# A change to a kernel

A Trainium2 kernel in Tile for eight cores. Each change is traced through the code before it is run; then its result is given, and at the end why.

## The inputs

From the reference program:

~~~python
D_MODEL = 2048
BATCH = 1
SEQ = 256
DEPTH = 1
GRID_W = 64
MEM_LEN = 256
Q_BLOCK = 128
ROPE_THETA = 10000.0
A_HEADS = 8
A_KV_HEADS = 2
A_GROUP = A_HEADS // A_KV_HEADS
A_HEAD_DIM = 128
A_WIDTH = A_HEADS * A_HEAD_DIM
B_HEADS = 8
B_Q_RANK = 512
B_KV_RANK = 512
B_NOPE = 128
B_ROPE = 64
B_V = 128
B_WIDTH = B_HEADS * B_V
MIX_WIDTH = A_WIDTH + B_WIDTH
COLS_QA = A_HEADS * A_HEAD_DIM
COLS_KA = A_KV_HEADS * A_HEAD_DIM
COLS_VA = A_KV_HEADS * A_HEAD_DIM
COLS_CQ = B_Q_RANK
COLS_CKV = B_KV_RANK
COLS_KR = B_ROPE
IN_COLS = COLS_QA + COLS_KA + COLS_VA + COLS_CQ + COLS_CKV + COLS_KR
SPLITS = (COLS_QA,
          COLS_QA + COLS_KA,
          COLS_QA + COLS_KA + COLS_VA,
          COLS_QA + COLS_KA + COLS_VA + COLS_CQ,
          COLS_QA + COLS_KA + COLS_VA + COLS_CQ + COLS_CKV)
MEM_HEADS = 4
MEM_HEAD_DIM = 128
MEM_WIDTH = MEM_HEADS * MEM_HEAD_DIM
D_FF = 4 * D_MODEL
ALPHA = (2.0 * DEPTH) ** 0.25
BETA = (8.0 * DEPTH) ** -0.25
LN_EPS = 1e-5
def setup_float32(seed: int = 0) -> dict:
    key = jax.random.key(0)
    ks = jax.random.split(key, 24)
    f32 = jnp.float32
    def w(k, fan_in, fan_out, scale=1.0):
        return jax.random.normal(k, (DEPTH, fan_in, fan_out), f32) * (fan_in ** -0.5) * scale
    def gain(k, n):
        return 1.0 + 0.02 * jax.random.normal(k, (DEPTH, n), f32)
    def bias(k, n):
        return 0.02 * jax.random.normal(k, (DEPTH, n), f32)
    return {
        "x": jax.random.normal(ks[0], (BATCH, SEQ, D_MODEL), f32),
        "mem": jax.random.normal(ks[1], (BATCH, MEM_LEN, D_MODEL), f32),
        "w_in": w(ks[2], D_MODEL, IN_COLS),
        "g_qa": gain(ks[3], A_HEAD_DIM),
        "g_ka": gain(ks[4], A_HEAD_DIM),
        "g_cq": gain(ks[5], B_Q_RANK),
        "w_uq": w(ks[6], B_Q_RANK, B_HEADS * (B_NOPE + B_ROPE)),
        "g_ckv": gain(ks[7], B_KV_RANK),
        "w_ukv": w(ks[8], B_KV_RANK, B_HEADS * (B_NOPE + B_V)),
        "w_out": w(ks[9], MIX_WIDTH, D_MODEL, BETA),
        "ln1_g": gain(ks[10], D_MODEL),
        "ln1_b": bias(ks[11], D_MODEL),
        "mem_ln_g": gain(ks[12], D_MODEL),
        "mem_ln_b": bias(ks[13], D_MODEL),
        "w_q_mem": w(ks[14], D_MODEL, MEM_WIDTH),
        "w_kv_mem": w(ks[15], D_MODEL, 2 * MEM_WIDTH),
        "w_o_mem": w(ks[16], MEM_WIDTH, D_MODEL, BETA),
        "ln2_g": gain(ks[17], D_MODEL),
        "ln2_b": bias(ks[18], D_MODEL),
        "w_mlp_in": w(ks[19], D_MODEL, D_FF, BETA),
        "w_mlp_out": w(ks[20], D_FF, D_MODEL, BETA),
        "ln3_g": gain(ks[21], D_MODEL),
        "ln3_b": bias(ks[22], D_MODEL),
    }
def setup_float32(seed=0):
    import zlib
    import numpy as np
    out = dict(_drawn_inputs(seed))
    spreads = {}
    factors = {'g_qa': 8.0,
     'g_ka': 8.0,
     'g_cq': 8.0,
     'g_ckv': 8.0,
     'ln1_g': 2.848,
     'ln1_b': 2.895,
     'mem_ln_g': 8.0,
     'mem_ln_b': 26.151,
     'ln2_g': 7.607,
     'ln2_b': 7.651,
     'ln3_g': 7.657,
     'ln3_b': 7.822}
    for name, (base, spread) in spreads.items():
        noise = np.random.default_rng([zlib.crc32(name.encode()), seed]).standard_normal(out[name].shape)
        drawn = base * np.exp(spread * noise) if base else spread * noise
        out[name] = __import__('jax').numpy.asarray(drawn.astype(out[name].dtype))
    for name, factor in factors.items():
        out[name] = (out[name] * factor).astype(out[name].dtype)
    return out
def setup_inputs():
    return {k: jnp.asarray(v).astype(jnp.bfloat16) for k, v in setup_float32(0).items()}
~~~

## The kernel

This version passes the check below.

~~~python
import math
from contextlib import ExitStack
import numpy as np
from concourse import mybir, bass
BF = mybir.dt.bfloat16
F32 = mybir.dt.float32
FR = mybir.dt.float32r
F16 = mybir.dt.float16
A = mybir.AluOpType
AF = mybir.ActivationFunctionType
AX = mybir.AxisListType
ALPHA = 2.0 ** 0.25
def input_shard_spec():
    r = ("core_a", "core_b", "hbm")
    return {
        "mem": (None, r, None),
        "w_uq": (None, None, r),
        "w_ukv": (None, None, r),
        "w_kv_mem": (None, None, r),
        "w_mlp_in": (None, None, r),
        "w_mlp_out": (None, r, None),
    }
def _consts():
    def table(rot, fn, signed):
        q = rot // 4
        f = (10000.0 ** (-np.arange(q, dtype=np.float32) / q)).astype(np.float32)
        t = np.zeros((rot, 64), np.float32)
        t[:rot // 2, :4] = np.repeat(fn(np.arange(4, dtype=np.float32)[None] * f[:, None]), 2, 0)
        col = np.arange(64, dtype=np.float32).reshape(2, 2, 16).transpose(1, 0, 2).reshape(64)
        t[rot // 2:] = np.repeat(fn(col[None] * f[:, None]), 2, 0)
        if signed:
            t[0::2] *= -1
        return t
    trig = np.concatenate([table(128, np.cos, False), table(128, np.sin, True),
                           np.concatenate([table(64, np.cos, False), table(64, np.sin, True)], 0)], 1)
    p = np.arange(128)
    ident = np.eye(128)
    perm = (p[:, None] == (p[None, :] ^ 1)) * 1.0
    dup = ((p[:, None] % 64) == (p[None, :] % 64)) * 1.0
    blk = ((p[:, None] % 32) == (p[None, :] % 32)) * (1.0 / 2048)
    m = np.arange(32)
    sel = [((p[:, None] % 16) == (m[None, :] % 16)) * ((m[None, :] // 16) == t) for t in range(2)]
    order = ((p[None, :] % 64 // 16) * 32 + p[None, :] // 64 * 16 + p[None, :] % 16 == p[:, None]) * 1.0
    return trig.astype(np.float32), np.concatenate([ident, perm, dup, blk] + sel + [order], 1)
def kernel(tc, ins, outs):
    nc = tc.nc
    G = [list(range(8))]
    out = outs[0][0]
    import ml_dtypes
    trig_np, cf_np = _consts()
    selj_np = (np.arange(4)[:, None] == np.arange(128)[None] // 32).astype(ml_dtypes.bfloat16)
    selj_d = nc.inline_tensor(selj_np, name="selj_c")
    m = np.arange(32)
    own_np = np.stack([np.concatenate([(np.arange(128)[:, None] == 32 * (c % 4) + m[None]) * (a == c // 4) for a in range(2)], 1) for c in range(8)]).astype(ml_dtypes.bfloat16)
    grp_np = np.repeat(np.arange(8)[:, None] // 4 == np.arange(2), 128, 0).astype(ml_dtypes.bfloat16)
    own_d = nc.inline_tensor(np.concatenate([own_np.reshape(1024, 64), grp_np], 1), name="own_c")
    trig_d = nc.inline_tensor(trig_np, name="trig_c")
    cf_d = nc.inline_tensor(cf_np.astype(ml_dtypes.bfloat16), name="cf_c")
    v, s, g, pe = nc.vector, nc.scalar, nc.gpsimd, nc.tensor
    nc.scalar.preload_act_table_set("natural_log_exp_and_others")
    with tc.manual_schedule(), tc.tile_pool(name="sb", bufs=1) as P, tc.tile_pool(name="ps", bufs=8, space=bass.MemoryType.PSUM) as PS:
        def T(shape, dt, name, tag=None, bufs=None):
            kw = {}
            if tag:
                kw["tag"] = tag
            if bufs:
                kw["bufs"] = bufs
            return P.tile(shape, dt, name=name, **kw)
        def psum(shape, dt, name):
            return PS.tile(shape, dt, name=name, tag="b")
        dma = nc.sync.dma_start
        pending = []
        def gate(inst):
            pending[:] = [inst]
        def load(dst, src):
            i = dma(dst, src)
            if pending:
                tc.add_manual_dep(i.ins, pending[0].ins.name, mybir.DependencyInfo(mybir.DependencyClass.Sync, mybir.DependencyReason.DATA), reason="send first")
                pending.clear()
            return i
        def kview(src):
            return src.rearrange("(k p) c -> p k c", p=128)
        def xload(q):
            load(x_sb[:, :, q * 512:(q + 1) * 512], ins["x"][0, :, q * 512:(q + 1) * 512].rearrange("(t p) c -> p t c", p=128))
        cT = T([128, 8, 256], FR, "cT", "G8", 2)
        mT = T([128, 8, 512], F16, "mT", "G8", 2)
        kvT = T([128, 8, 256], F16, "kvT")
        recv = [T([128, 2048], F16, f"recv{t}", f"rc{t}") for t in range(2)]
        early = T([128, 8192], FR, "early", "w1", 1)
        kvp = early[0:64, 0:2048].rearrange("p (r f) -> p r f", r=8)
        psel = early[0:64, 2048:3072].rearrange("p (b i d) -> p b i d", b=2, i=4)
        ex = ExitStack()
        cc = ex.enter_context(tc.collective(replica_groups=G, shared_outs=[cT[:], mT[:], kvT[:], recv[0][:], recv[1][:], kvp], sems=7))
        def send(cc, i, dst, src, after=None, **pat):
            cc.remote_dma_broadcast_einops(dst, src, remote_sem=cc.sems[i], **pat)
            if after is not None:
                tc.add_manual_dep(cc.last_trigger.ins, after.ins.name, mybir.DependencyInfo(mybir.DependencyClass.Sync, mybir.DependencyReason.DATA), reason="turn")
            cc.wait_inc(cc.sems[i], 16, acquire=[dst])
        AG = dict(repeat="R p f -> S p R f")
        A2A = dict(rearrange="R (S p) f -> S (R p) f")
        x_sb = T([128, 2, 2048], BF, "x_sb", "L8", 6)
        xload(0)
        cf = T([128, 704], BF, "cf")
        load(cf[:], cf_d[:])
        for q in range(1, 4):
            xload(q)
        idb, selb, order = cf[:, 0:128], cf[:, 512:576], cf[:, 576:704]
        pid = nc.sync.partition_id()
        xT = T([128, 16, 256], BF, "xT", "L8", 6)
        win1 = T([128, 2, 16, 128], BF, "win1", "L8", 6)
        wkvp = T([128, 16, 64], BF, "wkvp")
        def wslice(dst, off, n):
            load(dst, kview(ins["w_in"][0, :, bass.ds(off, n)]))
        for kh in range(2):
            load(win1[:, 0, 8 * kh:8 * kh + 8], kview(ins["w_in"][0, 1024 * kh:1024 * kh + 1024, bass.ds(pid * 128 + 1536, 128)]))
        selj = T([4, 128], BF, "selj")
        load(selj[:], selj_d[:])
        vecs = {}
        LNV = ["mem_ln", "ln1", "ln2", "ln3"]
        def load_vec(i):
            vecs[i] = T([4, 2, 512], BF, f"vecs{i}", "vecs", 3)
            for e, sfx in enumerate("gb"):
                load(vecs[i][:, e, :], ins[LNV[i] + "_" + sfx][0].rearrange("(j f) -> j f", j=4))
        load_vec(0)
        load_vec(1)
        gv = T([128, 8], BF, "gv")
        gv2 = T([128, 2], BF, "gv2")
        with nc.allow_non_contiguous_dma("small vectors"):
            load(gv[:, 0:4], ins["g_cq"][0].rearrange("(k p) -> p k", p=128))
            load(gv[:, 4:8], ins["g_ckv"][0].rearrange("(k p) -> p k", p=128))
        wkr = T([128, 16, 128], BF, "wkr", "kr4")
        load(wkr[:, :, 0:64], kview(ins["w_in"][0, :, 2560:2624]))
        wuq_b = T([128, 4, 256], BF, "wuq_b")
        load(wuq_b[:, :, 0:192], kview(ins["w_uq"][0]))
        wukv_b = T([128, 4, 256], BF, "wukv_b")
        load(wukv_b[:], kview(ins["w_ukv"][0]))
        trs = T([128, 192], F32, "trs")
        load(trs[:], trig_d[:])
        wz = T([128, 512], BF, "wz")
        g.memset(wz[:], 0.0)
        onesf = T([128, 128], F32, "onesf")
        g.memset(onesf[:], 1.0)
        ones = T([128, 128], FR, "ones")
        g.tensor_copy(ones[:], onesf[:])
        eps = T([128, 4], F32, "eps")
        g.memset(eps[:, 0:1], 1e-6)
        g.memset(eps[:, 1:2], 1e-5)
        g.memset(eps[:, 2:3], -0.5 * math.log(128.0))
        g.memset(eps[:, 3:4], -0.5 * math.log(192.0))
        def warm(n):
            pw = psum([128, 512], F32, "pw")
            for _ in range(n):
                pe.matmul(pw[:], lhsT=wz[:, 0:128], rhs=wz[:], start=True, stop=True)
        mats = T([128, 512], F32, "mats")
        g.tensor_copy(mats[:], cf[:, 0:512])
        idf, permf, dupf, blkf = [mats[:, 128 * i:128 * i + 128] for i in range(4)]
        idr = T([128, 128], FR, "idr")
        g.tensor_copy(idr[:], idf)
        permr = T([128, 128], FR, "permr")
        g.tensor_copy(permr[:], permf)
        idh = T([128, 128], F16, "idh")
        g.tensor_copy(idh[:], idb)
        selh = T([128, 64], F16, "selh")
        g.tensor_copy(selh[:], selb)
        ida = T([128, 128], FR, "ida")
        g.tensor_scalar(ida[:], idb, ALPHA, None, A.mult)
        warm(8)
        for kb in range(4):
            pt = psum([128, 4, 256], BF, "pt_x")
            for k4 in range(4):
                k = kb * 4 + k4
                for t in range(2):
                    pe.transpose(pt[:, k4].rearrange("p (t a c) -> p a t c", t=2, a=2)[:, t], x_sb[:, t, k * 128:(k + 1) * 128], order)
            v.tensor_copy(xT[:, kb * 4:kb * 4 + 2], pt[:, 0:2])
            s.activation(xT[:, kb * 4 + 2:kb * 4 + 4], pt[:, 2:4], AF.Copy)
        warm(5)
        def projT(w, name):
            p = psum([128, 256], F32, name)
            for k in range(16):
                pe.matmul(p[:], lhsT=w[:, k, :], rhs=xT[:, k, :], start=(k == 0), stop=(k == 15))
            return p
        pc = projT(win1[:, 0], "pc")
        c_own = T([128, 256], FR, "c_own")
        c_done = v.tensor_copy(c_own[:], pc[:])
        send(cc, 0, cT[:], c_own[:], **AG)
        for e in range(2):
            g.tensor_copy(wuq_b[:, :, 192 + e:256:2], wuq_b[:, :, 129 - e:192:2])
        trig = T([128, 3, 2, 4, 32], F32, "trig")
        def expand(i, p0, p1, rows):
            src = trs[p0:p1, 64 * i:64 * i + 64]
            for t in range(2):
                if rows:
                    r_ = src[:, 0:4].rearrange("p (r o) -> p r o", o=1).to_broadcast([p1 - p0, 4, 32])
                else:
                    r_ = src[:, 32 * t:32 * t + 32].rearrange("p (o c) -> p o c", o=1).to_broadcast([p1 - p0, 4, 32])
                g.tensor_copy(trig[p0:p1, i, t], r_)
        for q in range(4):
            expand(2, 32 * q, 32 * q + 32, q % 2 == 0)
        for i in range(2):
            expand(i, 0, 64, True)
            expand(i, 64, 128, False)
        cosa, sina, csb = [trig[:, i].rearrange("p t r c -> p (t r c)") for i in range(3)]
        def bcast_ln(i):
            t_ = T([128, 2, 512], BF, f"lnv{i}", "lnv", 3)
            for e in range(2):
                pb = psum([128, 512], F32, "pb")
                pe.matmul(pb[:], lhsT=selj[:], rhs=vecs[i][:, e, :], start=True, stop=True)
                s.activation(t_[:, e], pb[:], AF.Copy)
            return t_
        lnm = bcast_ln(0)
        for e in range(2):
            v.tensor_copy(wkr[:, :, 64 + e:128:2], wkr[:, :, 1 - e:64:2])
        gvf = T([128, 8], F32, "gvf")
        v.tensor_copy(gvf[:], gv[:])
        wuq, wukv = [early[:, 3072 + 1024 * i:4096 + 1024 * i].rearrange("p (k c) -> p k c", k=4) for i in range(2)]
        for k in range(4):
            s.activation(wukv[:, k], wukv_b[:, k], AF.Copy, scale=gvf[:, 4 + k:5 + k])
            v.tensor_scalar(wuq[:, k], wuq_b[:, k], gvf[:, k:k + 1], None, A.mult)
        gate(c_done)
        own = T([128, 66], BF, "own")
        load(own[:], own_d[bass.ds(pid * 128, 128), :])
        with nc.allow_non_contiguous_dma("small vectors"):
            load(gv2[:, 0:1], ins["g_qa"][0].rearrange("(p o) -> p o", o=1))
            load(gv2[:, 1:2], ins["g_ka"][0].rearrange("(p o) -> p o", o=1))
        mem_l = T([128, 512], BF, "mem_l")
        for j in range(4):
            load(mem_l[32 * j:32 * j + 32, :], ins["mem"][0, :, j * 512:(j + 1) * 512])
        wslice(wkvp[:], pid * 64 + 1024, 64)
        wslice(win1[:, 1], pid * 128, 128)
        wout = T([128, 2, 2048], BF, "wout")
        def load_wout(i):
            load(wout[:, i], ins["w_out"][0, bass.ds(pid * 128 + 1024 * i, 128), :])
        load_wout(1)
        load_vec(2)
        gvq = T([128, 2], F32, "gvq")
        g.tensor_copy(gvq[:], gv2[:])
        grpm = T([128, 2], F32, "grpm")
        g.tensor_copy(grpm[:], own[:, 64:66])
        for b in range(2):
            g.tensor_copy(psel[:, b].rearrange("p i d -> p (i d)"), wz[0:64, :])
        for i in range(4):
            g.tensor_scalar(psel[:, :, i, 64 * (i % 2):64 * (i % 2) + 64], mats[0:64, 0:256].rearrange("p (b d) -> p b d", b=2)[:, :, 0:64], grpm[0:64, i // 2:i // 2 + 1], None, A.mult)
        lms = T([128, 2], F32, "lms")
        def rstd(dst, src, n, ec, scale=None):
            s.activation(dst, src, AF.Ln, bias=eps[:, ec:ec + 1], scale=1.0 / n)
            s.activation(dst, dst, AF.Exp, scale=-0.5, bias=0.0 if scale is None else eps[:, scale:scale + 1])
        warm(4)
        pkr = projT(wkr, "pkr")
        ln1 = bcast_ln(1)
        def layernorm(y, gb, dst, nm):
            st = T([128, 2, 2], F32, nm + "st")
            jk = T([128, 256], F32, "junk", "lnn", 2)
            for h in range(2):
                v.tensor_reduce(st[:, h, 0:1], y[h], AX.X, A.add)
                s.activation(jk[:], y[1 - h], AF.Square, accum_out=st[:, 1 - h, 1:2])
            pm = psum([128, 2, 2], F32, nm + "pm")
            pe.matmul(pm[:].rearrange("p h c -> p (h c)"), lhsT=blkf, rhs=st[:].rearrange("p h c -> p (h c)"), start=True, stop=True)
            ms = T([128, 2], F32, nm + "ms")
            v.tensor_reduce(ms[:], pm[:].rearrange("p h c -> p c h"), AX.X, A.add)
            nv = T([128, 1], F32, nm + "nv")
            v.scalar_tensor_tensor(nv[:], ms[:, 0:1], ms[:, 0:1], ms[:, 1:2], A.mult, A.subtract)
            r = T([128, 1], F32, nm + "r")
            s.activation(r[:], nv[:], AF.Ln, bias=eps[:, 1:2], scale=-1.0)
            s.activation(r[:], r[:], AF.Exp, scale=-0.5)
            ns = []
            for h in range(2):
                n = T([128, 256], F32, nm + "n", "lnn", 2)
                v.scalar_tensor_tensor(n[:], y[h], ms[:, 0:1], gb[:, 0, 256 * h:256 * h + 256], A.subtract, A.mult)
                ns.append(n)
            for h in range(2):
                n = ns[h]
                v.scalar_tensor_tensor(dst[h], n[:], r[:], gb[:, 1, 256 * h:256 * h + 256], A.mult, A.add)
        def transpose4(src, dsts, ident, strided=False):
            cols = src[:, :].rearrange("p (f m) -> p m f" if strided else "p (m f) -> p m f", m=4)
            done = []
            for h in range(2):
                pt = psum([128, 2, 128], src.dtype, "pt4")
                for m in range(2):
                    pe.transpose(pt[:, m], cols[:, 2 * h + m], ident)
                if h == 1:
                    done.append(v.tensor_copy(dsts[h], pt[:]))
                else:
                    done.append(s.activation(dsts[h], pt[:], AF.Copy))
            return done
        sqc = [T([128, 4, 256], FR, f"sqc{i}", f"pa{i}") for i in range(2)]
        s.activation(sqc[1][:], cT[:, 4:8], AF.Square)
        v.tensor_tensor(sqc[0][:], cT[:, 0:4], cT[:, 0:4], A.mult)
        krc = T([128, 256], F32, "krc", "c1", 1)
        v.tensor_tensor(krc[:], pkr[:], csb, A.mult)
        def up(w, c0, base, name):
            p = psum([128, 256], F32, name)
            for k in range(4):
                pe.matmul(p[:], lhsT=w[:, k, c0:c0 + 128], rhs=cT[:, base + k, :], start=(k == 0), stop=(k == 3))
            return p
        pkn = up(wukv, 0, 4, "pkn")
        pqn = up(wuq, 0, 0, "pqn")
        pqr = up(wuq, 128, 0, "pqr")
        pssk = psum([128, 256], F32, "pssk")
        for k in range(4):
            pe.matmul(pssk[:], lhsT=ones[:], rhs=sqc[1][:, k, :], start=(k == 0), stop=(k == 3))
        pkd = psum([128, 256], F32, "pkd")
        pe.matmul(pkd[:], lhsT=dupf, rhs=krc[:], start=True, stop=True)
        pssq = psum([128, 4], F32, "pssq")
        for t in range(2):
            for k in range(4):
                pe.matmul(pssq[:, 2 * t:2 * t + 2], lhsT=sqc[0][:, k, t * 128:(t + 1) * 128], rhs=ones[:, 0:2], start=(k == 0), stop=(k == 3))
        rkB = T([128, 256], F32, "rkB")
        rstd(rkB[:], pssk[:], 512.0, 0)
        krd = T([128, 256], FR, "krd")
        s.activation(krd[:], pkd[:], AF.Copy)
        qn = T([128, 256], FR, "qn", "qn", 1)
        v.tensor_copy(qn[:], pqn[:])
        qr = T([128, 256], FR, "qr")
        v.tensor_tensor(qr[:], pqr[:], csb, A.mult)
        kn = T([128, 256], FR, "kn", "kn", 1)
        v.tensor_tensor(kn[:], pkn[:], rkB[:], A.mult)
        rqB = T([128, 4], F32, "rqB")
        rstd(rqB[:], pssq[:], 512.0, 0, 3)
        plm = psum([128, 2], F32, "plm")
        lmu = T([128, 2], F32, "lmu")
        lmv = T([128, 1], F32, "lmv")
        vT = T([128, 256], F16, "vT")
        jkm = T([128, 512], F32, "junkm", "yy", 1)
        pkvp = psum([64, 256], F32, "pkvp")
        def proj_kv(ks):
            for k in ks:
                pe.matmul(pkvp[:], lhsT=wkvp[:, k, :], rhs=xT[:, k, :], start=(k == 0), stop=(k == 15))
        proj_kv(range(8))
        scB = psum([128, 2, 256], F32, "scB")
        for t in range(2):
            pe.matmul(scB[:, t], lhsT=qn[:, t * 128:(t + 1) * 128], rhs=kn[:], start=True, stop=False)
            pe.matmul(scB[:, t], lhsT=qr[:, t * 128:(t + 1) * 128], rhs=krd[:], start=False, stop=True)
        proj_kv(range(8, 16))
        s.activation(jkm[:], mem_l[:], AF.Copy, accum_out=lms[:, 0:1])
        s.activation(jkm[:], mem_l[:], AF.Square, accum_out=lms[:, 1:2])
        kvp_own = T([64, 256], FR, "kvp_own")
        kvp_done = s.activation(kvp_own[:], pkvp[:], AF.Copy)
        send(cc, 6, kvp, kvp_own[:], **AG)
        gate(kvp_done)
        load_wout(0)
        load_vec(3)
        wkm = T([128, 16, 128], BF, "wkm", "kr4")
        load(wkm[:].rearrange("p (j m) c -> p j m c", j=4), ins["w_kv_mem"][0].rearrange("(j p m) c -> p j m c", j=4, m=4))
        wqm = [T([128, 8, 512], BF, f"wqm{h}", "L8", 6) for h in range(2)]
        def load_wqm(h, q):
            r0 = 1024 * h + 512 * q
            load(wqm[h][:, 4 * q:4 * q + 4], kview(ins["w_q_mem"][0, r0:r0 + 512]))
        load_wqm(0, 0)
        load_wqm(0, 1)
        pvb = up(wukv, 128, 4, "pvb")
        pe.matmul(plm[:], lhsT=blkf, rhs=lms[:], start=True, stop=True)
        def softmax(sc, rq, nm, extra=None):
            mx = T([128, 2], F32, nm + "mx")
            v.tensor_reduce(mx[:], sc[:], AX.X, A.max)
            nb = T([128, 2], F32, nm + "nb")
            v.scalar_tensor_tensor(nb[:], mx[:], -1.0, rq[:, 0:4:2], A.mult, A.mult)
            if extra is not None:
                extra()
            e = T([128, 2, 256], F16, nm + "e")
            sm = T([128, 2], F32, nm + "sm")
            for t in range(2):
                s.activation(e[:, t], sc[:, t], AF.Exp, bias=nb[:, t:t + 1], scale=rq[:, 2 * t:2 * t + 1], accum_out=sm[:, t:t + 1])
            return e, sm
        def normalise(e, sm, nm):
            rs = T([128, 2], F32, nm + "rs")
            dg = T([128, 2, 128], F16, nm + "dg")
            for t in range(2):
                v.reciprocal(rs[:, t:t + 1], sm[:, t:t + 1])
                v.tensor_scalar(dg[:, t], idh[:], rs[:, t:t + 1], None, A.mult)
            return e, dg
        held = {}
        def attend(pr, vt, oT, nm, late=False):
            e, dg = pr
            ptp = psum([128, 2, 256], F32, nm + "ptp")
            for t in range(2):
                for sb in range(2):
                    pe.matmul(ptp[:, sb, t * 128:(t + 1) * 128], lhsT=e[:, t, sb * 128:(sb + 1) * 128], rhs=dg[:, t], start=True, stop=True)
            pT = T([128, 2, 256], F16, nm + "pT", "smt", 1)
            v.tensor_copy(pT[:], ptp[:])
            held[nm] = (pT, vt, oT)
            if not late:
                attend_out(nm)
        def attend_out(nm):
            pT, vt, oT = held[nm]
            po = psum([128, 256], F32, nm + "po")
            for sb in range(2):
                pe.matmul(po[:], lhsT=vt[:, sb, :], rhs=pT[:, sb, :], start=(sb == 0), stop=(sb == 1))
            s.activation(oT, po[:], AF.Copy)
        def scale_v():
            v.tensor_tensor(vT[:], pvb[:], rkB[:], A.mult)
        eB, smB = softmax(scB, rqB, "B", scale_v)
        prB = normalise(eB, smB, "B")
        pvt = psum([128, 2, 128], F16, "pvt")
        for t in range(2):
            pe.transpose(pvt[:, t], vT[:, t * 128:(t + 1) * 128], idh[:])
        vB = T([128, 2, 128], F16, "vB")
        s.activation(vB[:], pvt[:], AF.Copy)
        pgs = psum([128, 2], F32, "pgs")
        pe.matmul(pgs[:], lhsT=permf, rhs=gvq[:], start=True, stop=True)
        gvs = T([128, 2], F32, "gvs")
        v.tensor_copy(gvs[:], pgs[:])
        pq = projT(win1[:, 1], "pq")
        s.activation(lmu[:], plm[:], AF.Copy)
        g.tensor_tensor(lmv[:], lmu[:, 0:1], lmu[:, 0:1], A.mult)
        g.tensor_tensor(lmv[:], lmu[:, 1:2], lmv[:], A.subtract)
        lmr = T([128, 1], F32, "lmr")
        s.activation(lmr[:], lmv[:], AF.Ln, bias=eps[:, 1:2])
        s.activation(lmr[:], lmr[:], AF.Exp, scale=-0.5)
        lmb = T([128, 1], F32, "lmb")
        g.tensor_scalar(lmb[:], lmu[:, 0:1], lmr[:], -1.0, A.mult, A.mult)
        mn = T([128, 512], F32, "mn", "yy", 1)
        s.activation(mn[:], mem_l[:], AF.Identity, scale=lmr[:], bias=lmb[:])
        g.tensor_tensor(mn[:], mn[:], lnm[:, 0], A.mult)
        g.tensor_tensor(mn[:], mn[:], lnm[:, 1], A.add)
        oT = T([128, 2, 256], F16, "oT")
        def turned(p, gains, col, tab, name):
            a = T([128, 256], F32, name)
            v.scalar_tensor_tensor(a[:], p[:], gains[:, col:col + 1], tab, A.mult, A.mult)
            return a
        def squared(p, name):
            sq = T([128, 256], FR, name + "_sq")
            s.activation(sq[:], p[:], AF.Square)
            return sq
        qraw = T([128, 256], FR, "qraw", "qn", 1)
        s.activation(qraw[:], pq[:], AF.Copy)
        qsq = squared(pq, "qa")
        def pick(b, base, name):
            p = psum([128, 256], F32, name)
            for i in range(4):
                pe.matmul(p[:], lhsT=psel[:, b, i], rhs=kvp[:, base + i], start=(i == 0), stop=(i == 3))
            return p
        q1 = turned(pq, gvq, 0, cosa, "q1")
        pk = pick(0, 0, "pk")
        ksq = squared(pk, "ka")
        ksw = pick(1, 0, "ksw")
        kss = psum([128, 256], F32, "kss")
        pe.matmul(kss[:], lhsT=ones[:], rhs=ksq[:], start=True, stop=True)
        qsw = psum([128, 256], F32, "qsw")
        pe.matmul(qsw[:], lhsT=permr[:], rhs=qraw[:], start=True, stop=True)
        qss = psum([128, 256], F32, "qss")
        for t in range(2):
            pe.matmul(qss[:, 2 * t:2 * t + 2], lhsT=qsq[:, t * 128:(t + 1) * 128], rhs=ones[:, 0:2], start=True, stop=True)
        pvT = pick(0, 4, "pvT")
        k1 = turned(pk, gvq, 1, cosa, "k1")
        k2 = turned(ksw, gvs, 1, sina, "k2")
        g.tensor_tensor(k1[:], k1[:], k2[:], A.add)
        q2 = turned(qsw, gvs, 0, sina, "q2")
        rk = T([128, 256], F32, "rkA", "qn2", 1)
        rstd(rk[:], kss[:], 128.0, 0)
        qA = T([128, 256], FR, "qA")
        v.tensor_tensor(qA[:], q1[:], q2[:], A.add)
        kA = T([128, 256], FR, "kA", "kn", 1)
        v.tensor_tensor(kA[:], k1[:], rk[:], A.mult)
        rqA = T([128, 4], F32, "rqA")
        rstd(rqA[:], qss[:, 0:4], 128.0, 0, 2)
        vTA = T([128, 256], F16, "vTA")
        s.activation(vTA[:], pvT[:], AF.Copy)
        mT_own = T([128, 4, 128], F16, "mT_own", "xto", 1)
        transpose4(mn, [mT_own[:, 0:2], mT_own[:, 2:4]], idf, strided=True)
        send(cc, 1, mT[:], mT_own[:].rearrange("p a b -> p (a b)"), **AG)
        pvA = psum([128, 2, 128], F16, "pvA")
        for t in range(2):
            pe.transpose(pvA[:, t], vTA[:, t * 128:(t + 1) * 128], idh[:])
        px = psum([128, 512], F32, "px")
        for t in range(2):
            for j in range(4):
                pe.matmul(px[32 * j:32 * j + 32, :], lhsT=own[:, 32 * t:32 * t + 32], rhs=x_sb[:, t, j * 512:(j + 1) * 512], start=(t == 0), stop=(t == 1))
        x_l = T([128, 512], FR, "x_l")
        s.activation(x_l[:], px[:], AF.Copy)
        scA = []
        for t in range(2):
            scA.append(psum([128, 256], F32, "scA"))
            pe.matmul(scA[t][:], lhsT=qA[:, t * 128:(t + 1) * 128], rhs=kA[:], start=True, stop=True)
        mxA, nbA, smA, rsA = [[T([128, 1], F32, f"{n}{t}") for t in range(2)] for n in ("mxA", "nbA", "smA", "rsA")]
        dgA = [T([128, 128], F16, f"dgA{t}") for t in range(2)]
        eA = [T([128, 256], F16, f"eA{t}") for t in range(2)]
        for t in range(2):
            v.tensor_reduce(mxA[t][:], scA[t][:], AX.X, A.max)
            v.scalar_tensor_tensor(nbA[t][:], mxA[t][:], -1.0, rqA[:, 2 * t:2 * t + 1], A.mult, A.mult)
            s.activation(eA[t][:], scA[t][:], AF.Exp, bias=nbA[t][:], scale=rqA[:, 2 * t:2 * t + 1], accum_out=smA[t][:])
        for t in range(2):
            v.reciprocal(rsA[t][:], smA[t][:])
            v.tensor_scalar(dgA[t][:], idh[:], rsA[t][:], None, A.mult)
        vA = T([128, 2, 128], F16, "vA")
        s.activation(vA[:], pvA[:], AF.Copy)
        attend(prB, vB, oT[:, 1], "B")
        pTA = []
        for t in range(2):
            ptp = psum([128, 2, 128], F32, "ptpA")
            for sb in range(2):
                pe.matmul(ptp[:, sb], lhsT=eA[t][:, sb * 128:(sb + 1) * 128], rhs=dgA[t][:], start=True, stop=True)
            pTA.append(T([128, 2, 128], F16, f"pTA{t}"))
            v.tensor_copy(pTA[t][:], ptp[:])
        ppB = []
        for j in range(4):
            ppB.append(psum([128, 512], F32, "ppB"))
            pe.matmul(ppB[j][:], lhsT=oT[:, 1, 0:128], rhs=wout[:, 1, j * 512:(j + 1) * 512], start=True, stop=False)
        for t in range(2):
            po = psum([128, 128], F32, "poA")
            for sb in range(2):
                pe.matmul(po[:], lhsT=vA[:, sb, :], rhs=pTA[t][:, sb, :], start=(sb == 0), stop=(sb == 1))
            s.activation(oT[:, 0, t * 128:(t + 1) * 128], po[:], AF.Copy)
        def residual(res, name):
            ps = []
            for h in range(2):
                pr_ = psum([128, 256], F32, name)
                pe.matmul(pr_[:], lhsT=ida[:], rhs=res[:, 256 * h:256 * h + 256], start=True, stop=False)
                ps.append(pr_)
            return ps
        def evac(i, dst, src):
            if i % 2 == 0:
                return v.tensor_copy(dst, src)
            return s.activation(dst, src, AF.Copy)
        part = [T([128, 2048], F16, f"part{t}", f"pa{t}") for t in range(2)]
        for t in range(2):
            for j in range(4):
                if t == 0:
                    pp = ppB[j]
                else:
                    pp = psum([128, 512], F32, "pp")
                    pe.matmul(pp[:], lhsT=oT[:, 1, 128:256], rhs=wout[:, 1, j * 512:(j + 1) * 512], start=True, stop=False)
                pe.matmul(pp[:], lhsT=oT[:, 0, t * 128:(t + 1) * 128], rhs=wout[:, 0, j * 512:(j + 1) * 512], start=False, stop=True)
                ev = evac(j, part[t][:, j * 512:(j + 1) * 512], pp[:])
                if t == 0 and j == 3:
                    send(cc, 2, recv[0][:], part[0][:], **A2A)
                if t == 1 and j % 2 == 1:
                    send(cc, 3 + j // 2, recv[1][:, (j - 1) * 512:(j + 1) * 512], part[1][:, (j - 1) * 512:(j + 1) * 512], **A2A)
        gate(ev)
        load_wqm(1, 0)
        load_wqm(1, 1)
        y1 = residual(x_l[:], "y1")
        pkv = psum([128, 256], F32, "pkv")
        mTv = mT[:].rearrange("p r (m j i) -> p m j r i", m=4, j=4)
        for k in range(16):
            pe.matmul(pkv[:], lhsT=wkm[:, k, :], rhs=mTv[:, k % 4, k // 4], start=(k == 0), stop=(k == 15))
        kv_own = T([128, 256], F16, "kv_own")
        kv_done = s.activation(kv_own[:], pkv[:], AF.Copy)
        send(cc, 5, kvT[:], kv_own[:], **AG)
        def reduce_scatter(pr_, recv, sel, pieces):
            for t, js in pieces:
                for h in range(2):
                    for j in js:
                        pe.matmul(pr_[h][32 * j:32 * j + 32, :], lhsT=sel[:, 32 * t:32 * t + 32], rhs=recv[t](j)[:, 256 * h:256 * h + 256], start=False, stop=(t == 1))
        reduce_scatter(y1, [lambda j, r=r: r[:, j * 512:(j + 1) * 512] for r in recv], selh, [(0, range(4)), (1, range(2)), (1, range(2, 4))])
        x1 = T([128, 512], FR, "x1")
        layernorm([y1[0][:], y1[1][:]], ln1, [x1[:, 0:256], x1[:, 256:512]], "l1")
        x1T = T([128, 4, 128], F16, "x1T")
        transpose4(x1, [x1T[:, 0:2], x1T[:, 2:4]], idr[:])
        ln2 = bcast_ln(2)
        ex.close()
        x2Tt = T([128, 2, 8, 256], BF, "x2T", "G8", 2)
        x2T = [x2Tt[:, h] for h in range(2)]
        fin = T([128, 2, 8, 256], BF, "fin", "G8", 2)
        rb0 = T([128, 2048], BF, "recvb0", "rc0")
        rb1 = T([128, 2048], BF, "recvb1", "rc1")
        cc = ex.enter_context(tc.collective(replica_groups=G, shared_outs=[x2Tt[:], fin[:], rb0[:], rb1[:]], sems=8))
        gate(kv_done)
        wom = []
        for h in range(2):
            w = T([128, 2, 2048], BF, f"wom{h}", "L8", 6)
            load(w[:], kview(ins["w_o_mem"][0, 256 * h:256 * h + 256]))
            wom.append(w)
        w1 = T([128, 16, 1024], BF, "w1", "w1", 1)
        w1v = w1[:].rearrange("p (j m) c -> p j m c", j=4)
        w1s = ins["w_mlp_in"][0].rearrange("(j m p) c -> p j m c", j=4, m=4)
        def load_w1(m):
            load(w1v[:, :, m], w1s[:, :, m])
        load_w1(0)
        load_w1(1)
        pqm = psum([128, 4, 32], F32, "pqm")
        pe.matmul(pqm[:].rearrange("p h i -> p (h i)"), lhsT=wz[:, 0:128], rhs=wz[:, 0:128], start=True, stop=False)
        for mh in range(2):
            for h in range(4):
                for j in range(4):
                    for m in (2 * mh, 2 * mh + 1):
                        k = 4 * j + m
                        pe.matmul(pqm[:, h], lhsT=wqm[k // 8][:, k % 8, h * 128:(h + 1) * 128], rhs=x1T[:, m, 32 * j:32 * j + 32], start=False, stop=(mh == 1 and h == 3 and j == 3 and m == 3))
        qm = T([128, 4, 32], F16, "qm")
        v.tensor_copy(qm[:], pqm[:])
        psc = psum([128, 256], F32, "psc")
        for h in range(4):
            pe.matmul(psc[32 * h:32 * h + 32, :], lhsT=qm[:, h, :], rhs=kvT[:, h, :], start=True, stop=True)
        vm = T([128, 2, 512], F16, "vm")
        pvm = psum([128, 2, 512], F16, "pvm")
        for h in range(4):
            for mb in range(2):
                pe.transpose(pvm[:, mb, h * 128:(h + 1) * 128], kvT[:, 4 + h, mb * 128:(mb + 1) * 128], idh[:])
        warm(2)
        y2 = residual(x1[:], "y2")
        mx = T([128, 1], F32, "mmx")
        v.tensor_reduce(mx[:], psc[:], AX.X, A.max)
        v.tensor_scalar(mx[:], mx[:], -(128.0 ** -0.5), None, A.mult)
        em = T([128, 256], F16, "em")
        sm = T([128, 1], F32, "msm")
        s.activation(em[:], psc[:], AF.Exp, bias=mx[:], scale=128.0 ** -0.5, accum_out=sm[:])
        s.activation(vm[:], pvm[:], AF.Copy)
        v.reciprocal(sm[:], sm[:])
        mdg = T([128, 128], F16, "mdg")
        v.tensor_scalar(mdg[:], idh[:], sm[:], None, A.mult)
        ppm = psum([128, 2, 128], F32, "ppm")
        for mb in range(2):
            pe.matmul(ppm[:, mb], lhsT=em[:, mb * 128:(mb + 1) * 128], rhs=mdg[:], start=True, stop=True)
        pmT = T([128, 2, 128], F16, "pmT")
        v.tensor_copy(pmT[:], ppm[:])
        warm(1)
        pom = psum([128, 4, 32], F32, "pom")
        for h in range(4):
            for mb in range(2):
                pe.matmul(pom[:, h], lhsT=vm[:, mb, h * 128:(h + 1) * 128], rhs=pmT[:, mb, 32 * h:32 * h + 32], start=(mb == 0), stop=(mb == 1))
        warm(1)
        om = T([128, 4, 32], F16, "om")
        v.tensor_copy(om[:], pom[:])
        for h in range(4):
            for e in range(2):
                for j in range(4):
                    pe.matmul(y2[e][32 * j:32 * j + 32, :], lhsT=om[:, h, :], rhs=wom[h // 2][:, h % 2, j * 512 + 256 * e:j * 512 + 256 * e + 256], start=False, stop=(h == 3))
        warm(2)
        x2 = T([128, 512], FR, "x2")
        layernorm([y2[0][:], y2[1][:]], ln2, [x2[:, 0:256], x2[:, 256:512]], "l2")
        x2o = [T([128, 2, 128], BF, f"x2o{h}") for h in range(2)]
        x2_done = transpose4(x2, [x2o[0][:], x2o[1][:]], idr[:])[1]
        for h in range(2):
            send(cc, h, x2T[h], x2o[h][:].rearrange("p a b -> p (a b)"), **AG)
        gate(x2_done)
        load_w1(2)
        load_w1(3)
        w2 = []
        for h in range(4):
            w = T([128, 2, 2048], BF, f"w2_{h}", "L8", 6)
            load(w[:], kview(ins["w_mlp_out"][0, 256 * h:256 * h + 256]))
            w2.append(w)
        hT = T([128, 8, 256], BF, "hT", "kr4")
        x2v = [x2T[h][:].rearrange("p r (m j t i) -> p m j t r i", m=2, j=4, t=2) for h in range(2)]
        phs = []
        for h in range(2):
            for f in range(8):
                if h == 0:
                    phs.append(psum([128, 256], F32, "ph"))
                ph = phs[f]
                for m in range(2):
                    for j in range(4):
                        pe.matmul(ph[:].rearrange("p (t c) -> p t c", t=2), lhsT=w1v[:, j, 2 * h + m, f * 128:(f + 1) * 128], rhs=x2v[h][:, m, j], start=(h == m == j == 0), stop=(h == m == 1 and j == 3))
                if h == 1:
                    rl = T([128, 256], F32, "rl", "rl", 2)
                    s.activation(rl[:], ph[:], AF.Relu)
                    v.tensor_tensor(hT[:, f], rl[:], rl[:], A.mult)
        part2 = [T([128, 2048], BF, f"partb{t}", f"pa{t}") for t in range(2)]
        ln3 = bcast_ln(3)
        for t in range(2):
            for j in range(4):
                pp = psum([128, 512], F32, "pp2")
                for f in range(8):
                    pe.matmul(pp[:], lhsT=hT[:, f, t * 128:(t + 1) * 128], rhs=w2[f // 2][:, f % 2, j * 512:(j + 1) * 512], start=(f == 0), stop=(f == 7))
                if t == 1 and j == 3:
                    v.tensor_copy(part2[t][:, 1536:1792], pp[:, 0:256])
                    s.activation(part2[t][:, 1792:2048], pp[:, 256:512], AF.Copy)
                else:
                    evac(j, part2[t][:, j * 512:(j + 1) * 512], pp[:])
                if t == 0 and j == 3:
                    send(cc, 2, rb0[:], part2[0][:], **A2A)
                if t == 1 and j > 0:
                    lo, hi = (0 if j == 1 else j * 512), j * 512 + 512
                    send(cc, 2 + j, rb1[:, lo:hi], part2[1][:, lo:hi], **A2A)
        y3 = residual(x2[:], "y3")
        warm(2)
        reduce_scatter(y3, [lambda j: rb0[:, j * 512:(j + 1) * 512], lambda j: rb1[:, j * 512:(j + 1) * 512]], selb, [(0, range(4)), (1, range(3)), (1, [3])])
        x3 = [T([128, 256], BF, f"x3_{h}") for h in range(2)]
        layernorm([y3[0][:], y3[1][:]], ln3, [x3[0][:], x3[1][:]], "l3")
        for h in range(2):
            send(cc, 6 + h, fin[:, h], x3[h][:], **AG)
        ex.close()
        ov = out.rearrange("(r q) (j h f) -> h j q r f", r=8, j=4, h=2)
        for h in range(2):
            for j in range(4):
                eng = nc.sync if j % 2 == 0 else nc.scalar
                eng.dma_start(ov[h, j], fin[32 * j:32 * j + 32, h])
~~~

## The check

Each version is built for the chip and then run in the instruction-level simulator with its race detector on. The run must end, and the outputs must be finite and agree with the reference within bounds. A version can fail by a data race, a semaphore race, a deadlock, NaN or inf, wrong values, a read of memory that it has not written, or a refusal by the build. The simulator fills memory that was never written with NaN and refuses most reads of bytes that still belong to an earlier tile. Tile gives a tile its slot at its first write; tiles of one tag take their slots in the order in which the code first writes them, while other ready work may be reordered; a deadlock over slots is found when the kernel is built.

## Change 1, to the kernel above

~~~diff
--- before.py
+++ after.py
@@ -98,6 +98,23 @@
             cc.wait_inc(cc.sems[i], 16, acquire=[dst])
         AG = dict(repeat="R p f -> S p R f")
         A2A = dict(rearrange="R (S p) f -> S (R p) f")
+        selj = T([4, 128], BF, "selj")
+        nc.scalar.dma_start(selj[:], selj_d[:])
+        gv = T([128, 8], BF, "gv")
+        gv2 = T([128, 2], BF, "gv2")
+        with nc.allow_non_contiguous_dma("small vectors"):
+            for k, nm in enumerate(("g_cq", "g_ckv")):
+                nc.scalar.dma_start(gv[:, 4 * k:4 * k + 4], ins[nm][0].rearrange("(k p) -> p k", p=128))
+            for k, nm in enumerate(("g_qa", "g_ka")):
+                nc.scalar.dma_start(gv2[:, k:k + 1], ins[nm][0].rearrange("(p o) -> p o", o=1))
+        vecs = {}
+        LNV = ["mem_ln", "ln1", "ln2", "ln3"]
+        def load_vec(i, eng):
+            vecs[i] = T([4, 2, 512], BF, f"vecs{i}", "vecs", 3)
+            for e, sfx in enumerate("gb"):
+                eng.dma_start(vecs[i][:, e, :], ins[LNV[i] + "_" + sfx][0].rearrange("(j f) -> j f", j=4))
+        for i in range(3):
+            load_vec(i, nc.scalar)
         x_sb = T([128, 2, 2048], BF, "x_sb", "L8", 6)
         xload(0)
         cf = T([128, 704], BF, "cf")
@@ -113,21 +130,6 @@
             load(dst, kview(ins["w_in"][0, :, bass.ds(off, n)]))
         for kh in range(2):
             load(win1[:, 0, 8 * kh:8 * kh + 8], kview(ins["w_in"][0, 1024 * kh:1024 * kh + 1024, bass.ds(pid * 128 + 1536, 128)]))
-        selj = T([4, 128], BF, "selj")
-        load(selj[:], selj_d[:])
-        vecs = {}
-        LNV = ["mem_ln", "ln1", "ln2", "ln3"]
-        def load_vec(i):
-            vecs[i] = T([4, 2, 512], BF, f"vecs{i}", "vecs", 3)
-            for e, sfx in enumerate("gb"):
-                load(vecs[i][:, e, :], ins[LNV[i] + "_" + sfx][0].rearrange("(j f) -> j f", j=4))
-        load_vec(0)
-        load_vec(1)
-        gv = T([128, 8], BF, "gv")
-        gv2 = T([128, 2], BF, "gv2")
-        with nc.allow_non_contiguous_dma("small vectors"):
-            load(gv[:, 0:4], ins["g_cq"][0].rearrange("(k p) -> p k", p=128))
-            load(gv[:, 4:8], ins["g_ckv"][0].rearrange("(k p) -> p k", p=128))
         wkr = T([128, 16, 128], BF, "wkr", "kr4")
         load(wkr[:, :, 0:64], kview(ins["w_in"][0, :, 2560:2624]))
         wuq_b = T([128, 4, 256], BF, "wuq_b")
@@ -219,9 +221,6 @@
         gate(c_done)
         own = T([128, 66], BF, "own")
         load(own[:], own_d[bass.ds(pid * 128, 128), :])
-        with nc.allow_non_contiguous_dma("small vectors"):
-            load(gv2[:, 0:1], ins["g_qa"][0].rearrange("(p o) -> p o", o=1))
-            load(gv2[:, 1:2], ins["g_ka"][0].rearrange("(p o) -> p o", o=1))
         mem_l = T([128, 512], BF, "mem_l")
         for j in range(4):
             load(mem_l[32 * j:32 * j + 32, :], ins["mem"][0, :, j * 512:(j + 1) * 512])
@@ -231,7 +230,6 @@
         def load_wout(i):
             load(wout[:, i], ins["w_out"][0, bass.ds(pid * 128 + 1024 * i, 128), :])
         load_wout(1)
-        load_vec(2)
         gvq = T([128, 2], F32, "gvq")
         g.tensor_copy(gvq[:], gv2[:])
         grpm = T([128, 2], F32, "grpm")
@@ -330,15 +328,19 @@
         for t in range(2):
             pe.matmul(scB[:, t], lhsT=qn[:, t * 128:(t + 1) * 128], rhs=kn[:], start=True, stop=False)
             pe.matmul(scB[:, t], lhsT=qr[:, t * 128:(t + 1) * 128], rhs=krd[:], start=False, stop=True)
-        proj_kv(range(8, 16))
+        pe.matmul(plm[:], lhsT=blkf, rhs=lms[:], start=True, stop=True)
         s.activation(jkm[:], mem_l[:], AF.Copy, accum_out=lms[:, 0:1])
         s.activation(jkm[:], mem_l[:], AF.Square, accum_out=lms[:, 1:2])
+        s.activation(lmu[:], plm[:], AF.Copy)
+        g.tensor_tensor(lmv[:], lmu[:, 0:1], lmu[:, 0:1], A.mult)
+        g.tensor_tensor(lmv[:], lmu[:, 1:2], lmv[:], A.subtract)
+        proj_kv(range(8, 16))
         kvp_own = T([64, 256], FR, "kvp_own")
         kvp_done = s.activation(kvp_own[:], pkvp[:], AF.Copy)
         send(cc, 6, kvp, kvp_own[:], **AG)
         gate(kvp_done)
         load_wout(0)
-        load_vec(3)
+        load_vec(3, nc.sync)
         wkm = T([128, 16, 128], BF, "wkm", "kr4")
         load(wkm[:].rearrange("p (j m) c -> p j m c", j=4), ins["w_kv_mem"][0].rearrange("(j p m) c -> p j m c", j=4, m=4))
         wqm = [T([128, 8, 512], BF, f"wqm{h}", "L8", 6) for h in range(2)]
@@ -348,7 +350,6 @@
         load_wqm(0, 0)
         load_wqm(0, 1)
         pvb = up(wukv, 128, 4, "pvb")
-        pe.matmul(plm[:], lhsT=blkf, rhs=lms[:], start=True, stop=True)
         def softmax(sc, rq, nm, extra=None):
             mx = T([128, 2], F32, nm + "mx")
             v.tensor_reduce(mx[:], sc[:], AX.X, A.max)
@@ -368,8 +369,7 @@
                 v.reciprocal(rs[:, t:t + 1], sm[:, t:t + 1])
                 v.tensor_scalar(dg[:, t], idh[:], rs[:, t:t + 1], None, A.mult)
             return e, dg
-        held = {}
-        def attend(pr, vt, oT, nm, late=False):
+        def attend_p(pr, nm):
             e, dg = pr
             ptp = psum([128, 2, 256], F32, nm + "ptp")
             for t in range(2):
@@ -377,11 +377,8 @@
                     pe.matmul(ptp[:, sb, t * 128:(t + 1) * 128], lhsT=e[:, t, sb * 128:(sb + 1) * 128], rhs=dg[:, t], start=True, stop=True)
             pT = T([128, 2, 256], F16, nm + "pT", "smt", 1)
             v.tensor_copy(pT[:], ptp[:])
-            held[nm] = (pT, vt, oT)
-            if not late:
-                attend_out(nm)
-        def attend_out(nm):
-            pT, vt, oT = held[nm]
+            return pT
+        def attend_o(pT, vt, oT, nm):
             po = psum([128, 256], F32, nm + "po")
             for sb in range(2):
                 pe.matmul(po[:], lhsT=vt[:, sb, :], rhs=pT[:, sb, :], start=(sb == 0), stop=(sb == 1))
@@ -389,20 +386,6 @@
         def scale_v():
             v.tensor_tensor(vT[:], pvb[:], rkB[:], A.mult)
         eB, smB = softmax(scB, rqB, "B", scale_v)
-        prB = normalise(eB, smB, "B")
-        pvt = psum([128, 2, 128], F16, "pvt")
-        for t in range(2):
-            pe.transpose(pvt[:, t], vT[:, t * 128:(t + 1) * 128], idh[:])
-        vB = T([128, 2, 128], F16, "vB")
-        s.activation(vB[:], pvt[:], AF.Copy)
-        pgs = psum([128, 2], F32, "pgs")
-        pe.matmul(pgs[:], lhsT=permf, rhs=gvq[:], start=True, stop=True)
-        gvs = T([128, 2], F32, "gvs")
-        v.tensor_copy(gvs[:], pgs[:])
-        pq = projT(win1[:, 1], "pq")
-        s.activation(lmu[:], plm[:], AF.Copy)
-        g.tensor_tensor(lmv[:], lmu[:, 0:1], lmu[:, 0:1], A.mult)
-        g.tensor_tensor(lmv[:], lmu[:, 1:2], lmv[:], A.subtract)
         lmr = T([128, 1], F32, "lmr")
         s.activation(lmr[:], lmv[:], AF.Ln, bias=eps[:, 1:2])
         s.activation(lmr[:], lmr[:], AF.Exp, scale=-0.5)
@@ -412,6 +395,17 @@
         s.activation(mn[:], mem_l[:], AF.Identity, scale=lmr[:], bias=lmb[:])
         g.tensor_tensor(mn[:], mn[:], lnm[:, 0], A.mult)
         g.tensor_tensor(mn[:], mn[:], lnm[:, 1], A.add)
+        prB = normalise(eB, smB, "B")
+        pvt = psum([128, 2, 128], F16, "pvt")
+        for t in range(2):
+            pe.transpose(pvt[:, t], vT[:, t * 128:(t + 1) * 128], idh[:])
+        vB = T([128, 2, 128], F16, "vB")
+        pgs = psum([128, 2], F32, "pgs")
+        pe.matmul(pgs[:], lhsT=permf, rhs=gvq[:], start=True, stop=True)
+        gvs = T([128, 2], F32, "gvs")
+        v.tensor_copy(gvs[:], pgs[:])
+        pq = projT(win1[:, 1], "pq")
+        pp_b = attend_p(prB, "B")
         oT = T([128, 2, 256], F16, "oT")
         def turned(p, gains, col, tab, name):
             a = T([128, 256], F32, name)
@@ -423,7 +417,7 @@
             return sq
         qraw = T([128, 256], FR, "qraw", "qn", 1)
         s.activation(qraw[:], pq[:], AF.Copy)
-        qsq = squared(pq, "qa")
+        qsq = squared(qraw, "qa")
         def pick(b, base, name):
             p = psum([128, 256], F32, name)
             for i in range(4):
@@ -443,7 +437,7 @@
         pvT = pick(0, 4, "pvT")
         k1 = turned(pk, gvq, 1, cosa, "k1")
         k2 = turned(ksw, gvs, 1, sina, "k2")
-        g.tensor_tensor(k1[:], k1[:], k2[:], A.add)
+        v.tensor_tensor(k1[:], k1[:], k2[:], A.add)
         q2 = turned(qsw, gvs, 0, sina, "q2")
         rk = T([128, 256], F32, "rkA", "qn2", 1)
         rstd(rk[:], kss[:], 128.0, 0)
@@ -455,12 +449,14 @@
         rstd(rqA[:], qss[:, 0:4], 128.0, 0, 2)
         vTA = T([128, 256], F16, "vTA")
         s.activation(vTA[:], pvT[:], AF.Copy)
+        s.activation(vB[:], pvt[:], AF.Copy)
         mT_own = T([128, 4, 128], F16, "mT_own", "xto", 1)
         transpose4(mn, [mT_own[:, 0:2], mT_own[:, 2:4]], idf, strided=True)
         send(cc, 1, mT[:], mT_own[:].rearrange("p a b -> p (a b)"), **AG)
         pvA = psum([128, 2, 128], F16, "pvA")
         for t in range(2):
             pe.transpose(pvA[:, t], vTA[:, t * 128:(t + 1) * 128], idh[:])
+        attend_o(pp_b, vB, oT[:, 1], "B")
         px = psum([128, 512], F32, "px")
         for t in range(2):
             for j in range(4):
@@ -483,7 +479,7 @@
             v.tensor_scalar(dgA[t][:], idh[:], rsA[t][:], None, A.mult)
         vA = T([128, 2, 128], F16, "vA")
         s.activation(vA[:], pvA[:], AF.Copy)
-        attend(prB, vB, oT[:, 1], "B")
+        warm(6)
         pTA = []
         for t in range(2):
             ptp = psum([128, 2, 128], F32, "ptpA")
~~~

### Trace

1. Hunks in order.
- `selj`, `gv`, `gv2`, `vecs` and `load_vec` move ahead of `xload(0)`, on the scalar queue; `load_vec(0..2)` fills tag `vecs` (3 slots).
- The old loads of `selj`, `gv`, `vecs`, then `gv2`, then `load_vec(2)` go.
- `pe.matmul(plm...)` moves ahead of the two `accum_out` activations; `lmu` and `lmv` follow; `proj_kv(range(8, 16))` now comes after.
- `load_vec(3, nc.sync)`; the old `plm` matmul goes.
- `attend` splits into `attend_p` and `attend_o`; `held` goes.
- `lmr`, `lmb` and `mn` move ahead of `normalise`; the `vB` copy moves after `vTA`.
- `attend_p` comes after `pq`; `squared` reads `qraw`; the k1 add moves from gpsimd to vector.
- `attend_o` comes after the `pvA` transposes; `warm(6)` takes the place of `attend`.

2. Early loads. Are `ins`, `selj_d` and `T` defined there? `selj_d` comes from `nc.inline_tensor` at the top, and `T` stands above. The first reader of `selj` and `vecs[0]` is `bcast_ln(0)`, after the loads; `gv` is read by `gvf`, and `gv2` by `gvq`. Tile orders each read behind the DMA that wrote it. The scalar queue issues hardware-generated DMAs, which the Trainium skill allows for plain copies with no cast; all of these are BF to BF. The `gv` and `gv2` rearranges stay inside `allow_non_contiguous_dma`.

3. Did `load` carry a gate that is now lost? `pending` is consumed by one load: after `gate(c_done)` that load is `own`, and it still is. After `gate(kvp_done)` it is `load_wout(0)`, as before. `load_vec(3, nc.sync)` bypasses `load`, but `pending` was already cleared by then.

4. Tag `vecs`, 3 slots: vecs0, vecs1, vecs2, then vecs3 in the slot of vecs0. vecs0 is read last by `bcast_ln(0)`, which depends only on `selj` and vecs0; vecs3 waits for it on the sync queue. `lnm` exists well before that point, so nothing circular arises.

5. The `plm` hunk. The lines now read, in order:
`pe.matmul(plm[:], lhsT=blkf, rhs=lms[:], start=True, stop=True)`
`s.activation(jkm[:], mem_l[:], AF.Copy, accum_out=lms[:, 0:1])`
`s.activation(jkm[:], mem_l[:], AF.Square, accum_out=lms[:, 1:2])`
`s.activation(lmu[:], plm[:], AF.Copy)`
Who writes `lms` before the matmul? Its creation is `lms = T([128, 2], F32, "lms")`, just before `rstd`. A search forward: `rstd` does not touch it, `layernorm` uses its own `st`, and no memset names it. The two `accum_out` operands are its only writers, and both stand after the matmul.

6. Could dependency tracking place the activations ahead of the matmul? Dependencies come from the access history in code order. The matmul is the first access to `lms`, with no earlier writer, so it gets no read-after-write edge. The later activations become writes after a read and must wait for the matmul. Reordering of ready work therefore cannot put a write of `lms` before this read: the edge runs the other way on every schedule. The tile has its own default tag with one slot and has received no write, so it does not even have a slot when the matmul reads it. All 128 partitions x 8 bytes of `rhs` are unwritten.

7. Is the value dead afterwards? `lmu` copies `plm`, `lmv` and `lmr` derive from it, and `mn` is scaled by `lmr` and biased by `lmb`; `mn` goes through `mT_own` to every core. The old second matmul was removed, so nothing recomputes `plm`. NaN would follow if the read were let through, but the read itself is the earlier event.

8. `pkvp` accumulation: k=0..7 before `scB`, k=8..15 after `plm`, in separate PSUM tiles. Two live tiles never share a bank, so the `start` of `scB` or `plm` cannot clear the bits of `pkvp`.

9. PSUM slots around the late `vB` copy. `pvt` now stays live past `pgs`, `pq`, `Bptp`, `pk`, `ksw`, `kss`, `qsw`, `qss` and `pvT`. Does that exceed 8? `pgs` is freed by `gvs`, `Bptp` by the `pT` copy, and `pq` by `qraw` and `q1`. At `pvT` the live ones are `pvt`, `pk`, `ksw`, `kss`, `qsw`, `qss` and `pvT`: seven. With slots taken from a free pool that fits. Under strict rotation, `qss`, the eighth tile after `pvt`, would want its slot, while ACT reads `qss` for `rqA` before copying `vB`; that would lock up. Slots are described as coming from a free pool, so this is a secondary risk only.

10. `squared(qraw, "qa")` squares an SBUF FR tile written on the line before: legal on the scalar engine and ordered. The k1 add on vector has both inputs in SBUF at partition 0, the same quadrant. `qraw` shares tag `qn` with `qn`, whose readers, the `scB` matmuls, come earlier.

11. `attend_o(pp_b, vB, oT[:, 1], "B")` follows the `vB` copy and the `oT` creation, and `ppB` reads `oT[:, 1]` later. `attend_p` needs `eB` and `dg`, both written earlier. `warm(6)` writes one fresh tile that nobody reads, from `wz`, which is memset long before.

12. Weighing. The moved `plm` matmul reads `lms` before either of its only two writers, on every schedule, and tracking fixes that order. A slot deadlock from the late `vB` copy is only possible under rotation. NaN in `mn` would be the consequence of the same read, not the first event. The forecast is a read of memory that was never written.

Verdict before the run: it reads memory that it has not written, or goes out of bounds (chance of passing: 3 in 100).

### Result

The version read memory that it had not written, or went out of bounds.

~~~text
concourse.bass_interp.WorkerFailure: Worker process crashed during simulation: 1 (exit code 1), 2 (exit code 1), 3 (exit code 1), 4 (exit code 1), 5 (exit code 1), 6 (exit code 1), 7 (exit code 1), 8 (exit code 1)
Worker 1 raised RuntimeError: Attempt to read data for sbuf tensor lms_313 (id: 46) accessed memory that's uninitialized
(The other workers' errors are in this exception's `raised`, and on stderr.)
~~~

## Trying a fix

Step 5 found it: the tensor `lms_313` in worker 1's message is `lms`, which the moved `plm` matmul reads ahead of both `accum_out` writes. The matmul needs both columns written, so it belongs between the Square activation and the `lmu` copy, still early as the change wants.

~~~diff
--- before.py
+++ after.py
@@ -329,7 +329,7 @@
             pe.matmul(scB[:, t], lhsT=qn[:, t * 128:(t + 1) * 128], rhs=kn[:], start=True, stop=False)
             pe.matmul(scB[:, t], lhsT=qr[:, t * 128:(t + 1) * 128], rhs=krd[:], start=False, stop=True)
-        pe.matmul(plm[:], lhsT=blkf, rhs=lms[:], start=True, stop=True)
         s.activation(jkm[:], mem_l[:], AF.Copy, accum_out=lms[:, 0:1])
         s.activation(jkm[:], mem_l[:], AF.Square, accum_out=lms[:, 1:2])
+        pe.matmul(plm[:], lhsT=blkf, rhs=lms[:], start=True, stop=True)
         s.activation(lmu[:], plm[:], AF.Copy)
         g.tensor_tensor(lmv[:], lmu[:, 0:1], lmu[:, 0:1], A.mult)
~~~

Both columns of `lms` now precede the matmul, and `lmu` follows it. TensorE waits for ScalarE there, but those activations need only `mem_l`, and what stands before them on ScalarE needs no matmul written after them, so no cycle forms. The remaining risk is the late `vB` copy: it keeps `pvt` live up to `pvT`, seven PSUM tiles of eight. That fits a free pool, while strict rotation would lock `qss` against `pvt`. A pass is likely. Chance of passing: 88 in 100.

The patched version passed the check.

The pass confirms the order of both `lms` writes, the matmul and the `lmu` copy, and that the late `vB` copy locks up no slot; the patched version was not run on a chip. The patch cures the fault. It gives up only the matmul's place above the activations: TensorE now waits for them before `proj_kv(range(8, 16))`. No run tested the other hunks alone.

## Why change 1 failed

Dependencies follow the accesses in code order, so an instruction that reads first has no earlier write to wait for. Before the change the matmul stood after both activations, following `pvb = up(wukv, 128, 4, "pvb")`, and that place alone gave it its wait.

A chip would be harmed too (not run): `plm` would hold sums of leftover SBUF bytes, and `mn` would carry them through `send(cc, 1, mT[:], ...)` to every core's memory attention.

The trace in hindsight. The forecast was right. Step 5 decided it, and step 6 closed the way out through reordering. The counts of step 9 hold: `qss` is the eighth tile after `pvt`, and seven tiles are live at `pvT`.

The aside in step 6, that `lms` has no slot when the matmul reads it, goes further than the run shows: the build did not stop there, and the simulator refused the read as uninitialized.

The doubt in step 9, a slot lock-up from the late `vB` copy, is settled for the build and the simulator: the patched version keeps that order and passes. Its rotation case was a guess about the allocator.

To carry over. When an instruction is moved earlier, list the writes whose values it reads, those through `accum_out` included, and check that each still stands above it, because a read does not wait for a write that the code places below it.
